# A change to a kernel

A Trainium2 kernel in Tile. Each change is traced through the code before it is run; then its result is given, and at the end why.

## The inputs

From the reference program:

~~~python
D_MODEL = 2048
BATCH = 1
SEQ = 256
DEPTH = 1
MEM_LEN = 256
D_FF = 5632
CONV_CH = 1536
CONV_WIDTH = 31
MLA_HEADS = 12
Q_LORA = 512
KV_LORA = 512
QK_NOPE = 128
QK_ROPE = 64
QK_DIM = QK_NOPE + QK_ROPE
V_HEAD = 128
MEM_HEADS = 4
MEM_HEAD_DIM = 256
N_BRANCH = 3
ROPE_THETA = 10000.0
EPS = 1e-6
Q_BLOCK = 128
IN_SIZES = (2 * CONV_CH, Q_LORA, KV_LORA, QK_ROPE, MEM_HEADS * MEM_HEAD_DIM, N_BRANCH * D_MODEL)
IN_COLS = 2 * CONV_CH + Q_LORA + KV_LORA + QK_ROPE + MEM_HEADS * MEM_HEAD_DIM + N_BRANCH * D_MODEL
kernel_name = "hybrid_gated_conformer_mla_memory_layer"
_first_inputs = setup_inputs
~~~

The reference program's inputs, by name, type and shape:

~~~text
x: float32 [1, 256, 2048]
mem: float32 [1, 256, 2048]
positions: int32 [1, 256]
g_ffn1: float32 [1, 2048]
w_ffn1_gu: float32 [1, 2048, 11264]
w_ffn1_down: float32 [1, 5632, 2048]
g_mix: float32 [1, 2048]
w_in: float32 [1, 2048, 11328]
b_gate: float32 [1, 6144]
conv_w: float32 [1, 31, 1536]
conv_b: float32 [1, 1536]
conv_ln_g: float32 [1, 1536]
conv_ln_b: float32 [1, 1536]
w_conv_out: float32 [1, 1536, 2048]
g_q_a: float32 [1, 512]
w_uq: float32 [1, 512, 2304]
g_kv_a: float32 [1, 512]
w_ukv: float32 [1, 512, 3072]
g_qnorm: float32 [1, 192]
g_knorm: float32 [1, 192]
w_mla_out: float32 [1, 1536, 2048]
g_mem: float32 [1, 2048]
w_mem_kv: float32 [1, 2048, 2048]
g_mqnorm: float32 [1, 256]
g_mknorm: float32 [1, 256]
w_mem_out: float32 [1, 1024, 2048]
w_out: float32 [1, 2048, 2048]
g_ffn2: float32 [1, 2048]
w_ffn2_gu: float32 [1, 2048, 11264]
w_ffn2_down: float32 [1, 5632, 2048]
~~~

## The kernel

This version passes the check below. Parts that the changes do not touch are left out, as marked.

~~~python
import heapq
import math
from contextlib import ExitStack
import numpy as np
import concourse.bass as bass
import concourse.tile as tile
from concourse import mybir
from concourse._compat import with_exitstack
from concourse.masks import make_identity
F32 = mybir.dt.float32
F32R = mybir.dt.float32r
I32 = mybir.dt.int32
AF = mybir.ActivationFunctionType
ALU = mybir.AluOpType
AX = mybir.AxisListType
P = 128
D = 2048
S = 256
D_FF = 5632
CONV_CH = 1536
CONV_W = 31
HEADS = 12
QK_NOPE = 128
QK_ROPE = 64
QK_DIM = 192
MEM_HEADS = 4
MEM_HD = 256
LORA = 512
EPS = 1e-6
ROPE_THETA = 10000.0
CB = 512
NCB = D // CB
PAD = CONV_W - 1
IN_CONV = 0
IN_CQ = 2 * CONV_CH
IN_CKV = IN_CQ + LORA
IN_KPE = IN_CKV + LORA
IN_MQ = IN_KPE + QK_ROPE
IN_GATE = IN_MQ + MEM_HEADS * MEM_HD
MASKED = -1.0e30
MAGIC = float(1.5 * 2.0 ** 23)
NB_GEN = 25
PAIRS = D // (2 * P)
HALF = D_FF // (4 * P)
SEVEN = (0, 2, 4)
N7 = len(SEVEN)
FFN_PLACES = [("raw", 8192)] * 3 + [("h", 8192)] * 3 + [("l", 8192)] * 3 + [("t", 6144), ("th", 6144), ("tl", 6144)]
def split_const(value, widths):
    parts, rest = [], value
    for w in widths:
        e = math.floor(math.log2(abs(rest)))
        q = 2.0 ** (e - w + 1)
        part = math.floor(rest / q) * q
        parts.append(float(part))
        rest -= part
    parts.append(float(np.float32(rest)))
    return parts
def inv_freqs():
    return (ROPE_THETA ** (-np.arange(0, QK_ROPE, 2) / QK_ROPE)).astype(np.float32)
class Layer:
    def __init__(self, ctx, tc, d, out):
        self.tc, self.nc, self.d, self.out = tc, tc.nc, d, out
        pool = lambda **kw: ctx.enter_context(tc.tile_pool(**kw))
        self.cst = pool(name="cst", bufs=1)
        self.gp = pool(name="gp", bufs=NB_GEN)
        self.sp = pool(name="sp", bufs=2)
        self.dp = pool(name="dp", bufs=1, space=bass.MemoryType.DRAM)
        self.accp = pool(name="accp", bufs=4, space=bass.MemoryType.PSUM)
        self.mp = pool(name="mp", bufs=4, space=bass.MemoryType.PSUM)
        self.n = 0
        self.slots = self.rings = self.place_of_g = None
        self.pin_dma = True
        self.clock = 0.0
        self.due = []
        self.pin = True
        self.begun = 0
    def ffn_stage(self):
        names = [t for t, _ in FFN_PLACES]
        order = {t: [i for i, n in enumerate(names) if n == t] for t in dict.fromkeys(names)}
        if self.rings is not None:
            for t, w in (("raw", "raw"), ("h", "wh"), ("l", "wl")):
                last = {i: -1 for i in order[t]}
                for age, j in enumerate(self.rings[w]):
                    if self.where[j] in last:
                        last[self.where[j]] = age
                order[t].sort(key=last.get)
        self.places([n for _, n in FFN_PLACES])
        self.rings, self.place_of_g = order, None
    def mix_stage(self):
        sizes, at, self.where = [], {}, {}
        for i, (t, _) in enumerate(FFN_PLACES):
            if t in ("raw", "h", "l"):
                at[i] = [len(sizes), len(sizes) + 1]
                sizes += [4096] * 2
        for i, js in at.items():
            for j in js:
                self.where[j] = i
        g = [len(sizes) + i for i in range(3)]
        sizes += [4096] * 3
        ring = {"bg": [len(sizes) + i for i in range(3)]}
        sizes += [2048] * 3
        halves = {t: [j for i in self.rings[t] for j in at[i]] for t in ("raw", "h", "l")}
        ring.update(raw=halves["raw"][:4], wh=halves["h"][:5], wl=halves["l"][:5])
# ... lines 104 to 106 left out
    def places(self, sizes):
        if self.slots is not None:
            self.slots.close()
        self.slots = ExitStack()
        self.pools = [self.slots.enter_context(self.tc.tile_pool(name=self.nm("p"), bufs=1)) for _ in sizes]
    def at(self, i, shape, dt, name):
        return self.pools[i].tile([P] + list(shape), dt, tag="p", name=self.nm(name))
    def slot(self, tag, shape, dt, name=None):
        ring = self.rings[tag]
        i = ring.pop(0)
        ring.append(i)
        return self.at(i, shape, dt, name or tag)
    def gen2(self, at, shape, dt=F32, name="g"):
        return self.at(self.place_of_g[at], shape, dt, name)
    def nm(self, s):
        self.n += 1
        return f"{s}_{self.n}"
    def gen(self, shape, dt=F32, name="g"):
        return self.gp.tile([P] + list(shape), dt, tag="gen", name=self.nm(name))
    def const(self, shape, dt=F32, name="c"):
        n = self.nm(name)
        return self.cst.tile(shape, dt, tag=n, name=n)
    def small(self, shape, name="st"):
        return self.sp.tile([P] + list(shape), F32, tag="small", bufs=24, name=self.nm(name))
    def acc(self):
        return self.accp.tile([P, CB], F32, tag="acc", name=self.nm("acc"))
    def misc(self):
        return self.mp.tile([P, CB], F32, tag="misc", name=self.nm("misc"))
    def junk(self):
        return self.sp.tile([P, CB], F32, tag="junk", bufs=2, name=self.nm("junk"))
    def defer(self, chunks, fn):
        self.n += 1
        heapq.heappush(self.due, (self.clock + chunks, self.n, fn))
    def tick(self, chunks):
        self.clock += chunks
        while self.due and self.due[0][0] <= self.clock:
            heapq.heappop(self.due)[2]()
    def until(self, ready):
        while not ready():
            heapq.heappop(self.due)[2]()
    def flush(self):
        self.until(lambda: not self.due)
    def pinned(self, ins, pin=False):
        return self.tc.keep_in_program_order(ins) if pin or self.pin else ins
    def chunk(self, W, k0, kk, c0, N):
        nc = self.nc
        raw = self.slot("raw", [kk, N], F32)
        nc.sync.dma_start(out=raw, in_=W[k0 * P:(k0 + kk) * P, c0:c0 + N].rearrange("(k p) c -> p k c", p=P))
        wh = self.slot("wh", [kk, N], F32R)
        self.pinned(nc.scalar.copy(wh, raw))
        wl = self.slot("wl", [kk, N], F32R)
        self.pinned(nc.vector.tensor_tensor(out=wl, in0=raw, in1=wh.bitcast(F32), op=ALU.subtract))
        return wh, wl
    def linear(self, W, c0, N, xT, nk, ahead=()):
        nc = self.nc
        ps = [self.acc()[:, :N] for _ in range(2)]
        step = max(2, 1024 // N)
        ahead = list(ahead)
        for k0 in range(0, nk, step):
            kk = min(step, nk - k0)
            wh, wl = ahead.pop(0) if ahead else self.chunk(W, k0, kk, c0, N)
            for j in range(kk):
                kt = k0 + j
                xh, xl = xT(kt)
                st, sp = kt == 0, kt == nk - 1
                for tt in range(2):
                    t = slice(tt * P, tt * P + P)
                    nc.tensor.matmul(ps[tt], xh[:, t], wh[:, j, :], start=st, stop=False)
                    nc.tensor.matmul(ps[tt], xl[:, t], wh[:, j, :], start=False, stop=False)
                    nc.tensor.matmul(ps[tt], xh[:, t], wl[:, j, :], start=False, stop=sp)
            self.tick(kk * N / 1024.0)
        return ps
    def rsqrt_mean(self, ss, n, dim, out=None):
        gp = self.nc.gpsimd
        v = self.small([n], "v")
        gp.tensor_scalar(out=v, in0=ss, scalar1=1.0 / dim, scalar2=EPS, op0=ALU.mult, op1=ALU.add)
        r = self.small([n], "r") if out is None else out
        gp.tensor_tensor(out=r, in0=v, in1=self.mhalf[:, :n], op=ALU.pow)
        return r
    def sumsq(self, acc_ap, src, scale=1.0, pin=False):
        j = self.junk()
        shp = src.shape
        n = 1
        for s in shp[1:]:
            n *= s
        self.pinned(self.nc.scalar.activation(out=j[:, :n], in_=src, func=AF.Square, scale=scale,
                                              accum_out=acc_ap), pin)
    def split_from(self, h, l, src, scale=None):
        nc = self.nc
        if scale is None:
            self.pinned(nc.scalar.copy(h, src))
            self.pinned(nc.vector.tensor_tensor(out=l, in0=src, in1=h.bitcast(F32), op=ALU.subtract))
        else:
            self.pinned(nc.scalar.activation(out=h, in_=src, func=AF.Identity, scale=scale))
            self.pinned(nc.vector.scalar_tensor_tensor(out=l, in0=src, scalar=scale, in1=h.bitcast(F32),
                                                       op0=ALU.mult, op1=ALU.subtract))
    def block_T(self, src, gain, delay=0.0, step=0.0):
        nc = self.nc
        t = {"left": 2}
        def piece(j0):
            if j0 == 0:
# ... lines 208 to 211 left out
            for j in range(2):
                for tt in range(2):
                    nc.tensor.transpose(ps[:, j, tt * P:(tt + 1) * P],
                                        src[:, tt, (j0 + j) * P:(j0 + j + 1) * P], self.ident)
            g0 = gain(j0)
            if g0 is None or isinstance(g0, float):
                self.split_from(h[:, j0:j0 + 2, :], l[:, j0:j0 + 2, :], ps, g0)
            else:
                for j in range(2):
                    self.split_from(h[:, j0 + j, :], l[:, j0 + j, :], ps[:, j, :], gain(j0 + j))
            t["left"] -= 1
        for i in range(2):
            if delay + i * step > 0:
                self.defer(delay + i * step, lambda i=i: piece(2 * i))
            else:
                piece(2 * i)
        return t
    def xT_fn(self, blocks):
        def get(kt):
            t = blocks[kt // 4]
            self.until(lambda: t["left"] < 2 - kt % 4 // 2)
            return t["h"][:, kt % 4, :], t["l"][:, kt % 4, :]
        return get
    def stats(self, xs, dim, delay, step=1.0, pin=False, t=None):
        t = {} if t is None else t
        ss = self.small([2, len(xs)], "ss")
        def one(c):
            for tt in range(2):
                self.sumsq(ss[:, tt, c:c + 1], xs[c][:, tt], pin=pin)
        def last():
            t["r"] = self.finish_stats(ss, dim)
        for c in range(len(xs)):
            self.defer(delay + step * c, lambda c=c: one(c))
        self.defer(delay + step * len(xs), last)
        return t
    def get(self, t, key="r"):
        self.until(lambda: key in t)
        return t[key]
    def setup(self):
        nc, d = self.nc, self.d
        self.ident = self.const([P, P], name="ident")
        make_identity(nc, self.ident)
        self.mhalf = self.const([P, 16], name="mhalf")
        nc.gpsimd.memset(self.mhalf, -0.5)
    def load_gains(self, rows, name, eng):
        st, total, spans = self.load_rows(rows, eng)
        return self.turn_rows(st, total, spans, name)
    def load_rows(self, rows, eng):
        total = sum(r.shape[0] // P for r in rows)
        st = self.gen([CB], F32, "rows")
        o, spans = 0, []
        for r in rows:
            n = r.shape[0] // P
            eng.dma_start(out=st[o:o + n, :P], in_=r.rearrange("(n p) -> n p", p=P))
            spans.append((o, n))
            o += n
        return st, total, spans
    def turn_rows(self, st, total, spans, name):
        nc = self.nc
        ps = self.misc()
        self.pinned(nc.tensor.transpose(ps[:, :total], st[:total, :P], self.ident[:total, :total]), name == "gains")
        cols = self.const([P, total], name=name)
        nc.scalar.copy(cols, ps[:, :total])
        return [cols[:, a:a + n] for a, n in spans]
    def load_mixer(self):
        nc, d = self.nc, self.d
        self.rows = self.load_rows(
            [d["g_mix"], d["g_ffn2"], d["conv_ln_g"], d["conv_ln_b"], d["conv_b"], d["g_q_a"],
             d["g_kv_a"], d["g_qnorm"][0:P], d["g_knorm"][0:P], d["g_mqnorm"], d["g_mknorm"]], nc.gpsimd)
        self.taps = []
        for b in range(3):
            st = self.gen([CB], F32, "taps")
            nc.gpsimd.dma_start(out=st[:CONV_W, :], in_=d["conv_w"][:, b * CB:(b + 1) * CB])
            self.taps.append(st)
    def setup_mixer(self):
        nc, d = self.nc, self.d
# ... lines 288 to 294 left out
        for b in range(3):
            st = self.taps[b]
            ps = self.misc()
            for j in range(4):
                self.pinned(nc.tensor.transpose(ps[:, j * CONV_W:(j + 1) * CONV_W], st[:CONV_W, j * P:(j + 1) * P],
                                                self.ident[:CONV_W, :CONV_W]), True)
            nc.vector.tensor_copy(self.cw[:, 4 * b:4 * b + 4, :].rearrange("p a b -> p (a b)"),
                                  ps[:, :4 * CONV_W])
# ... lines 303 to 311 left out
    def rope_tables(self):
# ... lines 313 to 315 left out
        invf = self.const([P, H2], name="invf")
        for i, f in enumerate(inv_freqs()):
            nc.gpsimd.memset(invf[:, i:i + 1], float(f))
        pi_ = self.const([P, 2], I32, name="posi")
        nc.gpsimd.dma_start(out=pi_, in_=d["positions"].rearrange("(t p) -> p t", p=P),
                            )
        pf = self.const([P, 2], name="posf")
        self.pinned(v.tensor_copy(pf, pi_), True)
        W = self.gen([16, 2, H2], F32, "rope")
        a, n1, n2, t, r = (W[:, i] for i in range(5))
# ... lines 326 to 328 left out
        TWO_PI = 2.0 * math.pi
        BIG = 4096.0 * TWO_PI
        def nearest(out, src, per):
            v.tensor_scalar(out=fl(out), in0=fl(src), scalar1=1.0 / per, scalar2=MAGIC, op0=ALU.mult, op1=ALU.add)
            v.tensor_scalar(out=fl(out), in0=fl(out), scalar1=MAGIC, scalar2=None, op0=ALU.subtract)
        def sub(acc, n, c):
            v.scalar_tensor_tensor(out=fl(acc), in0=fl(n), scalar=-c, in1=fl(acc), op0=ALU.mult, op1=ALU.add)
# ... lines 336 to 352 left out
        LIM = 3.1415925
        v.tensor_scalar(out=fl(a), in0=fl(a), scalar1=LIM, scalar2=-LIM, op0=ALU.min, op1=ALU.max)
        sn, cs, hs = W[:, 5], W[:, 6], W[:, 7]
        nc.scalar.activation(out=fl(sn), in_=fl(a), func=AF.Sin)
        nc.scalar.activation(out=fl(hs), in_=fl(a), func=AF.Sin, scale=0.5)
        v.tensor_tensor(out=fl(cs), in0=fl(hs), in1=fl(hs), op=ALU.mult)
        v.tensor_scalar(out=fl(cs), in0=fl(cs), scalar1=-2.0, scalar2=1.0, op0=ALU.mult, op1=ALU.add)
        self.rope = {}
        for nmq in ("g_qnorm", "g_knorm"):
            g = self.const([P, QK_ROPE], name="gr")
            nc.gpsimd.dma_start(out=g, in_=d[nmq][P:QK_DIM].partition_broadcast(P))
            C = self.const([P, 2, QK_ROPE], name="ropeC")
            Sn = self.const([P, 2, QK_ROPE], name="ropeS")
            for half in range(2):
                hs_ = slice(half * H2, (half + 1) * H2)
                ho_ = slice((1 - half) * H2, (2 - half) * H2)
                v.tensor_tensor(out=C[:, :, hs_], in0=cs, in1=g[:, hs_].unsqueeze(1).to_broadcast([P, 2, H2]),
                                op=ALU.mult)
                v.tensor_tensor(out=Sn[:, :, hs_], in0=sn, in1=g[:, ho_].unsqueeze(1).to_broadcast([P, 2, H2]),
                                op=ALU.mult)
            v.tensor_scalar(out=Sn[:, :, 0:H2], in0=Sn[:, :, 0:H2], scalar1=-1.0, scalar2=None, op0=ALU.mult)
            self.rope[nmq] = (C, Sn)
    def pair_chunk(self, W3, pr, cs, seven, step=4):
        nc = self.nc
        ka = slice(2 * pr * P, (2 * pr + 1) * P)
        kb = slice((2 * pr + 1) * P, (2 * pr + 2) * P)
        raw = self.slot("raw", [4, CB], F32)
        def split(src, tags, n, step):
            h = self.slot(tags[0], [n, CB], F32R)
            l = self.slot(tags[1], [n, CB], F32R)
            for o in range(0, n, step):
                r = slice(o, o + step)
                self.pinned(nc.scalar.copy(h[:, r], src[:, r]))
                self.pinned(nc.vector.tensor_tensor(out=l[:, r], in0=src[:, r], in1=h[:, r].bitcast(F32),
                                                    op=ALU.subtract))
            return [(h[:, i], l[:, i]) for i in range(n)]
        if not seven:
            for i, k in enumerate((ka, kb)):
                if step == 1:
                    for g in range(2):
                        self.pinned(nc.sync.dma_start(out=raw[:, 2 * i + g], in_=W3[k, g, cs]), self.pin_dma)
                else:
                    self.pinned(nc.sync.dma_start(out=raw[:, 2 * i:2 * i + 2], in_=W3[k, :, cs]), self.pin_dma)
            return split(raw, "hl", 4, step)
        nc.sync.dma_start(out=raw[:, 0:2], in_=W3[ka, :, cs])
        nc.sync.dma_start(out=raw[:, 2], in_=W3[kb, 1, cs])
        nc.sync.dma_start(out=raw[:, 3], in_=W3[kb, 0, cs])
        t = self.slot("t", [3, CB], F32)
        add = lambda o, x, y: nc.vector.tensor_tensor(out=o, in0=x, in1=y, op=ALU.add)
        add(t[:, 0:2], raw[:, 0:2], raw[:, 1:3])
        add(raw[:, 1], t[:, 0], raw[:, 2])
        add(t[:, 2], raw[:, 1], raw[:, 3])
        b11, t2, b22, b21 = split(raw, "hl", 4, 4)
        t1, t3, t4 = split(t, ("th", "tl"), 3, 3)
        return b11, t2, t1, t3, b21, t4, b22
    def mul(self, ps, x, w, st, sp):
        nc = self.nc
        (xh, xl), (wh, wl) = x, w
        nc.tensor.matmul(ps, xh, wh, start=st, stop=False)
        nc.tensor.matmul(ps, xl, wh, start=False, stop=False)
        nc.tensor.matmul(ps, xh, wl, start=False, stop=sp)
    def seven_forms(self, x, e):
        v = self.nc.vector
        v.tensor_tensor(out=e[:, 0:2], in0=x[:, 1:3], in1=x[:, 0:2], op=ALU.subtract)
        v.tensor_tensor(out=e[:, 2], in0=e[:, 1], in1=x[:, 0], op=ALU.add)
        v.tensor_tensor(out=x[:, 1], in0=x[:, 3], in1=e[:, 2], op=ALU.subtract)
        h = self.gen([7, P], F32R, "xsH")
        l = self.gen([7, P], F32R, "xsL")
        self.split_from(h[:, 0:4], l[:, 0:4], x)
        self.split_from(h[:, 4:7], l[:, 4:7], e)
        f = [(h[:, i], l[:, i]) for i in range(7)]
        return dict(a11=f[0], s3=f[1], a22=f[2], a12=f[3], s7=f[4], s5=f[5], s6=f[6])
    def eight_forms(self, x):
        hl = self.gen([2, 4, P], F32R, "xN")
        self.split_from(hl[:, 0], hl[:, 1], x)
        f = [(hl[:, 0, i], hl[:, 1, i]) for i in range(4)]
        return [[f[0], f[1]], [f[3], f[2]]]
    def pair_forms(self, xn, pr, g, seven):
        nc = self.nc
        ps = self.misc().rearrange("p (j t) -> p j t", j=4)
        o = 2 * (pr % 2)
        for j, (k, tt) in enumerate(((0, 0), (0, 1), (1, 1), (1, 0))):
            nc.tensor.transpose(ps[:, j], xn[:, tt, (o + k) * P:(o + k + 1) * P], self.ident)
        x = self.gen([7, P], F32, "xf")
        for k in range(2):
            nc.scalar.activation(out=x[:, 2 * k:2 * k + 2], in_=ps[:, 2 * k:2 * k + 2], func=AF.Identity,
                                 scale=g[:, 2 * pr + k:2 * pr + k + 1])
        return self.seven_forms(x[:, 0:4], x[:, 4:7]) if seven else self.eight_forms(x[:, 0:4])
    def quad(self, n8, n7, rest=None):
        return dict(F=[self.acc() for _ in range(4)], Q=None, E=None, begun=set(),
                    left=[n8 + n7] * 3 + [n8], done7=0, rest=rest)
    def put(self, q, i, x, w, last):
        self.mul(q["F"][i], x, w, i not in q["begun"], last)
        q["begun"].add(i)
    def eight(self, q, w, f, last=False):
        left = q["left"]
        for i in range(4):
            left[i] -= 1
        todo = [(2 * g + tt, k, g, tt) for k in range(2) for g in range(2) for tt in range(2)]
        for i, k, g, tt in sorted(todo) if last else todo:
            self.put(q, i, f[k][tt], w[2 * k + g], k == 1 and left[i] == 0)
    def seven(self, q, w, f):
        b11, t2, t1, t3, b21, t4, b22 = w
        if q["Q"] is None:
            q["Q"] = [self.misc() for _ in range(4)]
        st = q["done7"] == 0
        q["done7"] += 1
        for i, x, y in ((2, "s5", t1), (3, "s7", t3), (0, "a11", b11), (1, "s6", t2)):
            self.mul(q["Q"][i], f[x], y, st, q["done7"] == N7)
        for i, x, y in ((1, "a22", t4), (0, "a12", b21), (2, "s3", b22)):
            q["left"][i] -= 1
            self.put(q, i, f[x], y, q["left"][i] == 0)
        if q["done7"] == N7:
            self.remainders(q)
            q["done7"], q["Q"] = 0, None
            if q["rest"] is not None:
                q["rest"](q["E"])
    def remainders(self, q):
        nc, v = self.nc, self.nc.vector
        p1, q6, p5, p7 = q["Q"]
        q["E"] = e = [self.gen([2, CB], F32, "E") for _ in range(2)]
        nc.scalar.copy(e[0][:, 0], p1)
        v.tensor_tensor(out=e[0][:, 1], in0=q6, in1=e[0][:, 0], op=ALU.subtract)
        v.tensor_tensor(out=e[1][:, 0], in0=e[0][:, 1], in1=p5, op=ALU.subtract)
        v.scalar_tensor_tensor(out=e[0][:, 1], in0=e[0][:, 1], scalar=-1.0, in1=p7, op0=ALU.mult, op1=ALU.subtract)
        v.tensor_tensor(out=e[1][:, 1], in0=e[1][:, 0], in1=p7, op=ALU.add)
    def run_pairs(self, units, end=None):
        def chunk(n):
            _, pr, seven, _, W3, cs, _, _ = units[n]
            self.begun += 1
            return self.pair_chunk(W3, pr, cs, seven, 1 if self.begun == 1 else 2 if self.begun < 7 else 4)
        w = chunk(0)
        for n, (q, pr, seven, forms, W3, cs, last, after) in enumerate(units):
            q, f = q(), forms(pr)
            if n + 1 < len(units):
                nxt = chunk(n + 1)
            elif end is not None:
                end()
            if seven:
                self.seven(q, w, f)
            else:
                self.eight(q, w, f, last)
            w = nxt
            self.tick(4.0)
            after(q)
    def plain_run(self, W3, cs, blocks, after):
        get = self.xT_fn(blocks)
        def forms(pr):
            r = []
            for k in range(2):
                h, l = get(2 * pr + k)
                r.append([(h[:, tt * P:tt * P + P], l[:, tt * P:tt * P + P]) for tt in range(2)])
            return r
        q = self.lazy(lambda: self.quad(PAIRS, 0))
        return [(q, pr, False, forms, W3, cs, pr == PAIRS - 1, lambda q, pr=pr: after(pr, q)) for pr in range(PAIRS)]
    def mixed_run(self, W3, cs, forms, after):
        q = self.lazy(lambda: self.quad(PAIRS - N7, N7))
        return [(q, pr, pr in SEVEN, forms.__getitem__, W3, cs, pr == PAIRS - 1,
                 lambda q, pr=pr: after(pr, q)) for pr in range(PAIRS)]
    def prepare(self, forms, xs, c, gain, rstd_):
        rstd = self.get(rstd_)
        for tt in range(2):
            self.nc.scalar.activation(out=xs[c][:, tt], in_=xs[c][:, tt], func=AF.Identity, scale=rstd[:, tt:tt + 1])
        for pr in (2 * c, 2 * c + 1):
            forms[pr] = self.pair_forms(xs[c], pr, gain, pr in SEVEN)
    def lazy(self, make):
        got = []
        def get():
            if not got:
                got.append(make())
            return got[0]
        return get
    def ffn(self, W, forms, W_down, load, done, blocks=None, xs=None, gain=None, rstd_=None, between=None):
        nc = self.nc
        W3 = W.rearrange("k (g f) -> k g f", g=2)
        hT = []
        def turn(h):
            t = self.gen([2, 4, P], F32, "hT")
            hT.append(t)
            for pr in range(2):
                ps = self.misc().rearrange("p (j t) -> p j t", j=4)
                for j, (k, tt) in enumerate(((0, 0), (0, 1), (1, 1), (1, 0))):
                    nc.tensor.transpose(ps[:, j], h[:, tt, (2 * pr + k) * P:(2 * pr + k + 1) * P], self.ident)
                nc.scalar.copy(t[:, pr], ps)
        NB = D_FF // CB
        def after(b, pos, q):
            if b == 0 and blocks is not None and PAIRS - 5 <= pos < PAIRS - 1:
                self.prepare(forms, xs, pos - (PAIRS - 5), gain, rstd_)
            if b == NB - 1:
                forms.pop(pos)
                hidden(pos - (PAIRS - 2))
            if pos < PAIRS - 1:
                return
            F, E = q["F"], q["E"]
            if E is None:
                rstd = self.get(rstd_)
            if between is not None and b < 2:
                between[b]()
            sg = self.gen([2, CB], F32, "sg")
            h = self.gen([2, CB], F32, "h")
            for tt in range(2):
                if E is None:
                    nc.scalar.activation(out=sg[:, tt], in_=F[tt], func=AF.Silu, scale=rstd[:, tt:tt + 1])
                else:
                    nc.vector.tensor_tensor(out=sg[:, tt], in0=F[tt], in1=E[0][:, tt], op=ALU.add)
                    nc.scalar.activation(out=sg[:, tt], in_=sg[:, tt], func=AF.Silu)
            for tt in range(2):
                if E is None:
                    nc.vector.scalar_tensor_tensor(out=h[:, tt], in0=F[2 + tt], scalar=rstd[:, tt:tt + 1],
                                                   in1=sg[:, tt], op0=ALU.mult, op1=ALU.mult)
                else:
                    nc.vector.tensor_tensor(out=h[:, tt], in0=F[2 + tt], in1=E[1][:, tt], op=ALU.add)
            if E is not None:
                nc.vector.tensor_tensor(out=h, in0=h, in1=sg, op=ALU.mult)
            self.defer(4.0 * 6 - 1, lambda: turn(h))
        units = []
        for b in range(NB):
            cs = slice(b * CB, (b + 1) * CB)
            then = lambda pos, q, b=b: after(b, pos, q)
            if b == 0 and blocks is not None:
                units += self.plain_run(W3, cs, blocks, then)
            else:
                units += self.mixed_run(W3, cs, forms, then)
        hid = {}
        ys = {}
        def hidden(m):
            half, p = divmod(m, HALF)
            if half not in (0, 2) or m < 0:
                return
            pr = half // 2 * HALF + p
            self.until(lambda: pr // 2 < len(hT))
            x = hT[pr // 2][:, pr % 2]
            hid[pr] = (self.seven_forms(x, self.gen([3, P], F32, "xf")) if p in SEVEN else self.eight_forms(x))
        def rest(g):
            def add(E):
                for c in (0, 1):
                    nc.vector.scalar_tensor_tensor(out=ys[2 * g + c], in0=E[c], scalar=0.5, in1=ys[2 * g + c],
                                                   op0=ALU.mult, op1=ALU.add)
            return add
        runs = ((1, 0), (0, 0), (0, 1), (1, 1))
        q0 = self.lazy(lambda: self.quad(2 * (HALF - N7), 2 * N7, rest(0)))
        q1 = [self.lazy(lambda: self.quad(HALF - N7, N7, rest(1))) for _ in range(2)]
        for r, (g, half) in enumerate(runs):
            V = W_down[:, g * 2 * CB:(g + 1) * 2 * CB].rearrange("k (g f) -> k g f", g=2)
            q = q0 if g == 0 else q1[half]
            units += [(q, half * HALF + p, p in SEVEN, hid.__getitem__, V, slice(0, CB), p == HALF - 1 and r != 1,
                       lambda q, m=r * HALF + p: down(m, q)) for p in range(HALF)]
        def down(m, q):
            r, p = divmod(m, HALF)
            g, half = runs[r]
            if r in (1, 3):
                hid.pop(half * HALF + p)
            hidden(m + 2)
            if r < 2 and p == 0:
                for c in (2 * g, 2 * g + 1):
                    ys[c] = load(c)
            if p < HALF - 1 or r == 1:
                return
            for c in range(2):
                y = ys[2 * g + c]
                for tt in range(2):
                    nc.vector.scalar_tensor_tensor(out=y[:, tt], in0=q["F"][2 * c + tt], scalar=0.5, in1=y[:, tt],
                                                   op0=ALU.mult, op1=ALU.add)
                if r > 1:
                    done(2 * g + c, y)
        return units
    def finish_stats(self, ss, dim):
        s2 = self.small([2], "s2")
        self.nc.vector.tensor_reduce(out=s2, in_=ss, axis=AX.X, op=ALU.add)
        return self.rsqrt_mean(s2, 2, dim)
    def gains(self, name, c):
        g = getattr(self, name)
        return lambda j: g[:, 4 * c + j:4 * c + j + 1]
    def run(self):
# ... lines 627 to 631 left out
        mem_v = d["mem"].rearrange("(t p) c -> p t c", p=P)
        ms, memT, xs, forms = [], [], [], {}
        rmem, rstd = {}, {}
        self.kvd = [self.dp.tile([P, 2, CB], F32, tag=f"kv{c}", name=f"kv{c}") for c in range(NCB)]
        self.ssk = self.const([P, 2, 2, 2], name="ssmk")
        def load_in(to, v, c):
            x = self.gen([2, CB], F32, "x")
            n = CB // 2 if to is ms and c == 0 else CB
            for o in range(0, CB, n):
                self.pinned(nc.sync.dma_start(out=x[:, :, o:o + n], in_=v[:, :, c * CB + o:c * CB + o + n]), True)
            to.append(x)
        def turn_m(c):
            memT.append(self.block_T(ms[c], lambda j: self.g_mem[:, 4 * c + j:4 * c + j + 1], 0.0, 0.1))
        def mem_unit(g, pos, q):
            n = PAIRS * g + pos
            self.pin = False
            self.pin_dma = n < 4
            if n < 3:
# ... lines 650 to 652 left out
            if n == 2:
                self.stats(ms, D, 0.1, 2.0, True, rmem)
            if 3 <= n < 3 + NCB:
                load_in(xs, x_v, n - 3)
            if n == 6:
                self.stats(xs, D, 0.1, 2.0, True, rstd)
            if n in (9, 11, 13, 14):
                self.prepare(forms, xs, {9: 0, 11: 1, 13: 2, 14: 3}[n], self.g_ffn1, rstd)
            if pos < PAIRS - 1:
                return
            r = self.get(rmem)
            kv = []
            for c in range(2):
# ... lines 666 to 676 left out
        turn_m(0)
        W3 = d["w_mem_kv"].rearrange("k (h g f) -> k h g f", h=2, g=2)
        units = []
        for g in range(2):
            units += self.plain_run(W3[:, g], slice(0, CB), memT, lambda pos, q, g=g: mem_unit(g, pos, q))
        xd = [self.dp.tile([P, 2, CB], F32, tag=f"xd{c}", name=f"xd{c}") for c in range(NCB)]
        xd2 = [self.dp.tile([P, 2, CB], F32, tag=f"xe{c}", name=f"xe{c}") for c in range(NCB)]
        xm, bm = [None] * NCB, [None] * NCB
        ahead = []
        def residual(v):
            def load(c):
                x = self.gen([2, CB], F32, "x")
                nc.gpsimd.dma_start(out=x, in_=v(c))
                return x
            return load
        def done1(c, x):
            nc.gpsimd.dma_start(out=xd[c], in_=x)
            xm[c] = x
            bm[c] = self.block_T(x, self.gains("g_mix", c), *((24.0, 2.0) if c < 2 else (1.0, 1.0)))
        def end1():
            self.mix_stage()
            ahead.extend(self.chunk(d["w_in"], k0, 2, CONV_CH, CB) for k0 in (0, 2))
        units += self.ffn(d["w_ffn1_gu"], forms, d["w_ffn1_down"], residual(lambda c: x_v[:, :, c * CB:(c + 1) * CB]),
                          done1, between=(self.load_mixer, self.setup_mixer))
        self.run_pairs(units, end1)
        rstd = self.stats(xm, D, 2.5, 1.0)
        merged = self.mixer(self.xT_fn(bm), rstd, ahead)
        mT = merged
        xs, blocks = [], []
        for c in range(NCB):
            x = self.gen([2, CB], F32, "x1")
            nc.gpsimd.dma_start(out=x, in_=xd[c])
            xs.append(x)
        for c in range(NCB):
            ps = self.linear(d["w_out"], c * CB, CB, self.xT_fn(mT), D // P)
            for tt in range(2):
                nc.vector.tensor_tensor(out=xs[c][:, tt], in0=ps[tt], in1=xs[c][:, tt], op=ALU.add)
            blocks.append(self.block_T(xs[c], self.gains("g_ffn2", c), 1.0, 1.0))
        rstd = self.stats(xs, D, 2.5, 1.0)
        self.ffn_stage()
        for c in range(NCB):
            nc.gpsimd.dma_start(out=xd2[c], in_=xs[c])
        def done2(c, x):
            for tt in range(2):
                nc.scalar.dma_start(out=out_v[:, tt, c * CB:(c + 1) * CB], in_=x[:, tt])
        self.run_pairs(self.ffn(d["w_ffn2_gu"], {}, d["w_ffn2_down"], residual(lambda c: xd2[c]), done2,
                                blocks, xs, self.g_ffn2, rstd))
        self.slots.close()
    def mixer(self, xT, rstd_, ahead):
        nc, d = self.nc, self.d
        W = d["w_in"]
        KT = D // P
# ... lines 729 to 732 left out
        for b in range(3):
            p2 = self.linear(W, CONV_CH + b * CB, CB, xT, KT, ahead if b == 0 else ())
            if b == 0:
                r0 = self.get(rstd_)
                self.rmix = rstd = self.const([P, 2], name="rmix")
                nc.vector.tensor_copy(rstd, r0)
# ... lines 739 to 746 left out
            def piece(j0, a, b):
                ps = self.misc().rearrange("p (j t) -> p j t", j=2)
                for j in range(2):
                    for tt in range(2):
                        nc.tensor.transpose(ps[:, j, tt * P:(tt + 1) * P],
                                            a[:, tt, (j0 + j) * P:(j0 + j + 1) * P], self.ident)
                for j in range(2):
                    ch = 4 * b + j0 + j
                    dst = aT[ch // 3][:, ch % 3, :]
                    nc.scalar.copy(dst[:, PAD:], ps[:, j])
                    nc.scalar.activation(out=ys[ch // 4][:, ch % 4], in_=dst[:, 0:S], func=AF.Identity,
                                         scale=self.cw[:, ch, 0:1], bias=self.cv_b[:, ch:ch + 1])
# ... lines 759 to 766 left out
        def q_head(h, src):
            i, hh = h // 2, h % 2
            sl = slice(hh * MEM_HD, (hh + 1) * MEM_HD)
            for tt in range(2):
                nc.scalar.activation(out=mq[i][:, tt, sl], in_=src[tt], func=AF.Identity, scale=rstd[:, tt:tt + 1])
            self.defer(1.0 + 1.5 * h, lambda: self.head_sumsq(ssq, mq, h))
# ... lines 773 to 797 left out
        omT = self.mem_attention(mq, kv[:2], kv[2:], ssq, self.ssk)
        oT = [{"h": self.gen([4, S], F32R, "oH"), "l": self.gen([4, S], F32R, "oL"), "left": 0} for _ in range(3)]
        merged = [None] * NCB
        gates = {}
        def gate(i, c):
            gates[i, c] = self.gate_block(W, xT, i, c)
        def y_c(c):
            ps = self.linear(d["w_mem_out"], c * CB, CB, self.xT_fn(omT), 8)
            m = merged[c] = self.gen([2, CB], F32, "merged")
            g = gates.pop((2, c))
            for tt in range(2):
                nc.vector.scalar_tensor_tensor(out=m[:, tt], in0=g[:, tt], scalar=1.0, in1=ps[tt],
                                               op0=ALU.add, op1=ALU.mult)
# ... lines 811 to 815 left out
        for pr in range(HEADS // 2):
# ... lines 817 to 820 left out
        def add(c, ps, g):
            for tt in range(2):
                t = self.sp.tile([P, CB], F32, tag="junk", bufs=2, name=self.nm("madd"))
                nc.vector.scalar_tensor_tensor(out=t, in0=g[:, tt], scalar=1.0, in1=ps[tt],
                                               op0=ALU.add, op1=ALU.mult)
                nc.vector.tensor_tensor(out=merged[c][:, tt], in0=t, in1=merged[c][:, tt], op=ALU.add)
# ... lines 827 to 838 left out
    def gate_block(self, W, xT, i, c):
        nc = self.nc
        off = i * D + c * CB
        ps = self.linear(W, IN_GATE + off, CB, xT, D // P)
        bias = self.slot("bg", [CB], F32)
        nc.gpsimd.dma_start(out=bias, in_=self.d["b_gate"][off:off + CB].partition_broadcast(P))
        g = self.gen([2, CB], F32, "gate")
        for tt in range(2):
            nc.vector.scalar_tensor_tensor(out=g[:, tt], in0=ps[tt], scalar=self.rmix[:, tt:tt + 1], in1=bias,
                                           op0=ALU.mult, op1=ALU.add)
            nc.scalar.activation(out=g[:, tt], in_=g[:, tt], func=AF.Tanh, scale=0.5)
        return g
    def latent(self, W, c0, xT, KT, gain):
        nc = self.nc
        ps = self.linear(W, c0, CB, xT, KT)
        c = self.gen([2, CB], F32, "lat")
        for tt in range(2):
            nc.scalar.activation(out=c[:, tt], in_=ps[tt], func=AF.Identity, scale=self.rmix[:, tt:tt + 1])
        t = self.block_T(c, lambda j: gain[:, j:j + 1], 1.0, 1.0)
        rr = self.const([P, 2], name="rlat")
        def norm():
            ss = self.small([2], "ssl")
            for tt in range(2):
                self.sumsq(ss[:, tt:tt + 1], c[:, tt])
            self.rsqrt_mean(ss, 2, LORA, rr)
        self.defer(3.0, norm)
        return t, rr
    def conv(self, aT, ys):
# ... lines 867 to 872 left out
        def channel_mean(tiles):
            t = self.gen([4, S], F32, "lns")
            nc.vector.tensor_tensor(out=t, in0=tiles[0], in1=tiles[1], op=ALU.add)
            nc.vector.tensor_tensor(out=t, in0=t, in1=tiles[2], op=ALU.add)
            nc.vector.tensor_tensor(out=t[:, 0:2], in0=t[:, 0:2], in1=t[:, 2:4], op=ALU.add)
            nc.vector.tensor_tensor(out=t[:, 0], in0=t[:, 0], in1=t[:, 1], op=ALU.add)
            ps = self.misc()
            nc.tensor.matmul(ps[:, :S], self.ones, t[:, 0], start=True, stop=True)
            return ps[:, :S]
        m = self.gen2(0, [4, S], F32, "lnm")
        yT = []
        def centre():
            nc.scalar.activation(out=m[:, 0], in_=channel_mean(ys), func=AF.Identity, scale=1.0 / CONV_CH)
            for y in ys:
                nc.vector.tensor_tensor(out=y, in0=y, in1=m[:, 0:1].to_broadcast([P, 4, S]), op=ALU.subtract)
            self.sq = [self.gen2(1 + i, [4, S], F32, "lnq") for i in range(3)]
            for y, q in zip(ys, self.sq):
                nc.scalar.activation(out=q, in_=y, func=AF.Square)
        def scale():
            nc.scalar.activation(out=m[:, 1], in_=channel_mean(self.sq), func=AF.Sqrt, scale=1.0 / CONV_CH,
                                 bias=self.eps)
            nc.vector.reciprocal(m[:, 2], m[:, 1])
        def third(b):
            y = ys[b]
            nc.vector.tensor_tensor(out=y, in0=y, in1=m[:, 2:3].to_broadcast([P, 4, S]), op=ALU.mult)
            for j in range(4):
                ch = 4 * b + j
                nc.scalar.activation(out=y[:, j], in_=y[:, j], func=AF.Silu, scale=self.ln_g[:, ch:ch + 1],
                                     bias=self.ln_b[:, ch:ch + 1])
            h = self.gen2(1 + 2 * b, [4, S], F32R, "yH")
            l = self.gen2(2 + 2 * b, [4, S], F32R, "yL") if b < 2 else self.gen([4, S], F32R, "yL")
            self.split_from(h, l, y)
            yT.append({"h": h, "l": l, "left": 0})
# ... lines 906 to 910 left out
    def head_sumsq(self, ss, tiles, h):
        i, hh = h // 2, h % 2
        for tt in range(2):
            self.sumsq(ss[:, i, tt, hh:hh + 1], tiles[i][:, tt, hh * MEM_HD:(hh + 1) * MEM_HD])
# ... lines 915 to 927 left out
        def keys(h):
            i, hh = h // 2, h % 2
            hd = slice(hh * MEM_HD, (hh + 1) * MEM_HD)
            for tt in range(2):
                nc.vector.tensor_scalar(out=mk[i][:, tt, hd], in0=mk[i][:, tt, hd], scalar1=rk[:, i, tt, hh:hh + 1],
                                        scalar2=None, op0=ALU.mult)
# ... lines 934 to 970 left out
        def probs(h, t):
            e = t["e"]
            ps = self.misc().rearrange("p (j t) -> p j t", j=2)
            for kt in range(2):
                for tt in range(2):
                    nc.tensor.transpose(ps[:, kt, tt * P:(tt + 1) * P], e[:, 0, tt, kt * P:(kt + 1) * P], self.ident)
            nc.scalar.copy(e[:, 1], ps)
        def values(h, t):
            i, hh = h // 2, h % 2
            e = t["e"]
            o = self.misc().rearrange("p (j t) -> p j t", j=2)
            for dv in range(2):
                c = hh * MEM_HD + dv * P
                for kt in range(2):
                    nc.tensor.matmul(o[:, dv], mv[i][:, kt, c:c + P], e[:, 1, kt], start=kt == 0, stop=kt == 1)
            self.split_from(omT[i]["h"][:, 2 * hh:2 * hh + 2], omT[i]["l"][:, 2 * hh:2 * hh + 2], o)
# ... lines 987 to 992 left out
    def mla_pair(self, pr, cqT, ckvT, krot, sskp, oT):
# ... lines 994 to 1003 left out
        for tt in range(2):
# ... lines 1005 to 1009 left out
            tmp = self.sp.tile([P, 2, QK_ROPE], F32, tag="rt", bufs=2, name=self.nm("rt"))
# ... lines 1011 to 1043 left out
        T = {}
# ... lines 1045 to 1086 left out
        def probs(h):
            e = T["e", h]
            ps = self.misc()
            for j in range(3):
                nc.tensor.transpose(ps[:, j * P:(j + 1) * P], e[:, j * P:(j + 1) * P], self.ident)
            nc.scalar.copy(e[:, 2 * S:2 * S + 3 * P], ps[:, 0:3 * P])
        def values(h):
            e, head = T["e", h], 2 * pr + h
            o = self.misc()[:, :S]
            nc.tensor.matmul(o, rv[:, 0, 1, h], e[:, 2 * S:3 * S], start=True, stop=False)
            nc.tensor.matmul(o[:, P:], rv[:, 1, 1, h], e[:, 3 * S:3 * S + P], start=False, stop=True)
            t = oT[head // 4]
            self.split_from(t["h"][:, head % 4], t["l"][:, head % 4], o)
# ... lines 1100 to 1105 left out
def tile_hybrid_layer(ctx: ExitStack, tc: tile.TileContext, *aps):
    d = {n: a for n, a in zip(_INS, aps)}
    Layer(ctx, tc, {n: a[0] for n, a in d.items()}, aps[len(_INS)][0]).run()
_INS = ["x", "mem", "positions", "g_ffn1", "w_ffn1_gu", "w_ffn1_down", "g_mix", "w_in", "b_gate", "conv_w",
# ... lines 1110 to 1112 left out
_OUTS = [((1, S, D), "float32")]
def kernel(**inputs):
# ... lines 1115 to 1118 left out
    for name in _INS:
        a = np.ascontiguousarray(inputs[name])
        arrays[f"in_{name}_dram"] = a
        args.append(nc.dram_tensor(f"in_{name}_dram", a.shape, mybir.dt.from_np(a.dtype), kind="ExternalInput").ap())
    for i, (shape, dtype) in enumerate(_OUTS):
        dt = mybir.dt.from_np(np.dtype(dtype))
        args.append(nc.dram_tensor(f"out_{i}_dram", shape, dt, kind="ExternalOutput").ap())
# ... lines 1126 to 1130 left out
~~~

## The check

Each version is built for the chip and then run in the instruction-level simulator with its race detector on. The run must end, and the outputs must be finite and agree with the reference within bounds. A version can fail by a data race, a semaphore race, a deadlock, NaN or inf, wrong values, a read of memory that it has not written, or a refusal by the build. The simulator fills memory that was never written with NaN and refuses most reads of bytes that still belong to an earlier tile. Tile gives a tile its slot at its first write; tiles of one tag take their slots in the order in which the code first writes them, while other ready work may be reordered; a deadlock over slots is found when the kernel is built.

## Change 1, to the kernel above

~~~diff
--- before.py
+++ after.py
@@ -40,10 +40,12 @@
 MASKED = -1.0e30
 MAGIC = float(1.5 * 2.0 ** 23)
 NB_GEN = 25
+G4 = (2, 5, 8)
+GUP = (0, 2, 4, 6)
 PAIRS = D // (2 * P)
 HALF = D_FF // (4 * P)
 SEVEN = (0, 2, 4)
-N7 = len(SEVEN)
+SEVEN_UP = (0, 2, 4, 6)
 FFN_PLACES = [("raw", 8192)] * 3 + [("h", 8192)] * 3 + [("l", 8192)] * 3 + [("t", 6144), ("th", 6144), ("tl", 6144)]
 def split_const(value, widths):
     parts, rest = [], value
@@ -411,41 +413,40 @@
         nc.tensor.matmul(ps, xh, wh, start=st, stop=False)
         nc.tensor.matmul(ps, xl, wh, start=False, stop=False)
         nc.tensor.matmul(ps, xh, wl, start=False, stop=sp)
-    def seven_forms(self, x, e):
+    def seven_forms(self, x):
         v = self.nc.vector
-        v.tensor_tensor(out=e[:, 0:2], in0=x[:, 1:3], in1=x[:, 0:2], op=ALU.subtract)
-        v.tensor_tensor(out=e[:, 2], in0=e[:, 1], in1=x[:, 0], op=ALU.add)
-        v.tensor_tensor(out=x[:, 1], in0=x[:, 3], in1=e[:, 2], op=ALU.subtract)
-        h = self.gen([7, P], F32R, "xsH")
-        l = self.gen([7, P], F32R, "xsL")
-        self.split_from(h[:, 0:4], l[:, 0:4], x)
-        self.split_from(h[:, 4:7], l[:, 4:7], e)
-        f = [(h[:, i], l[:, i]) for i in range(7)]
-        return dict(a11=f[0], s3=f[1], a22=f[2], a12=f[3], s7=f[4], s5=f[5], s6=f[6])
+        v.tensor_tensor(out=x[:, 4:6], in0=x[:, 1:3], in1=x[:, 0:2], op=ALU.subtract)
+        v.tensor_tensor(out=x[:, 6], in0=x[:, 5], in1=x[:, 0], op=ALU.add)
+        v.tensor_tensor(out=x[:, 7], in0=x[:, 3], in1=x[:, 6], op=ALU.subtract)
+        h = self.gen([8, P], F32R, "xsH")
+        l = self.gen([8, P], F32R, "xsL")
+        self.split_from(h, l, x)
+        return {n: (h[:, i], l[:, i]) for i, n in enumerate(("a11", "a21", "a22", "a12", "s7", "s5", "s6", "s3"))}
     def eight_forms(self, x):
         hl = self.gen([2, 4, P], F32R, "xN")
         self.split_from(hl[:, 0], hl[:, 1], x)
-        f = [(hl[:, 0, i], hl[:, 1, i]) for i in range(4)]
-        return [[f[0], f[1]], [f[3], f[2]]]
+        return {n: (hl[:, 0, i], hl[:, 1, i]) for i, n in enumerate(("a11", "a21", "a22", "a12"))}
     def pair_forms(self, xn, pr, g, seven):
         nc = self.nc
         ps = self.misc().rearrange("p (j t) -> p j t", j=4)
         o = 2 * (pr % 2)
         for j, (k, tt) in enumerate(((0, 0), (0, 1), (1, 1), (1, 0))):
             nc.tensor.transpose(ps[:, j], xn[:, tt, (o + k) * P:(o + k + 1) * P], self.ident)
-        x = self.gen([7, P], F32, "xf")
+        x = self.gen([8, P], F32, "xf")
         for k in range(2):
             nc.scalar.activation(out=x[:, 2 * k:2 * k + 2], in_=ps[:, 2 * k:2 * k + 2], func=AF.Identity,
                                  scale=g[:, 2 * pr + k:2 * pr + k + 1])
-        return self.seven_forms(x[:, 0:4], x[:, 4:7]) if seven else self.eight_forms(x[:, 0:4])
-    def quad(self, n8, n7, rest=None):
+        return self.seven_forms(x) if seven else self.eight_forms(x[:, 0:4])
+    def quad(self, n8, n7, rest=None, times=1):
         return dict(F=[self.acc() for _ in range(4)], Q=None, E=None, begun=set(),
-                    left=[n8 + n7] * 3 + [n8], done7=0, rest=rest)
+                    left=[(n8 + n7) * times] * 3 + [n8 * times], done7=0, n7=n7, rest=rest)
     def put(self, q, i, x, w, last):
         self.mul(q["F"][i], x, w, i not in q["begun"], last)
         q["begun"].add(i)
     def eight(self, q, w, f, last=False):
         left = q["left"]
+        if isinstance(f, dict):
+            f = [[f["a11"], f["a21"]], [f["a12"], f["a22"]]]
         for i in range(4):
             left[i] -= 1
         todo = [(2 * g + tt, k, g, tt) for k in range(2) for g in range(2) for tt in range(2)]
@@ -458,11 +459,11 @@
         st = q["done7"] == 0
         q["done7"] += 1
         for i, x, y in ((2, "s5", t1), (3, "s7", t3), (0, "a11", b11), (1, "s6", t2)):
-            self.mul(q["Q"][i], f[x], y, st, q["done7"] == N7)
+            self.mul(q["Q"][i], f[x], y, st, q["done7"] == q["n7"])
         for i, x, y in ((1, "a22", t4), (0, "a12", b21), (2, "s3", b22)):
             q["left"][i] -= 1
             self.put(q, i, f[x], y, q["left"][i] == 0)
-        if q["done7"] == N7:
+        if q["done7"] == q["n7"]:
             self.remainders(q)
             q["done7"], q["Q"] = 0, None
             if q["rest"] is not None:
@@ -505,16 +506,16 @@
             return r
         q = self.lazy(lambda: self.quad(PAIRS, 0))
         return [(q, pr, False, forms, W3, cs, pr == PAIRS - 1, lambda q, pr=pr: after(pr, q)) for pr in range(PAIRS)]
-    def mixed_run(self, W3, cs, forms, after):
-        q = self.lazy(lambda: self.quad(PAIRS - N7, N7))
-        return [(q, pr, pr in SEVEN, forms.__getitem__, W3, cs, pr == PAIRS - 1,
+    def mixed_run(self, W3, cs, forms, after, seven=SEVEN):
+        q = self.lazy(lambda: self.quad(PAIRS - len(seven), len(seven)))
+        return [(q, pr, pr in seven, forms.__getitem__, W3, cs, pr == PAIRS - 1,
                  lambda q, pr=pr: after(pr, q)) for pr in range(PAIRS)]
     def prepare(self, forms, xs, c, gain, rstd_):
         rstd = self.get(rstd_)
         for tt in range(2):
             self.nc.scalar.activation(out=xs[c][:, tt], in_=xs[c][:, tt], func=AF.Identity, scale=rstd[:, tt:tt + 1])
         for pr in (2 * c, 2 * c + 1):
-            forms[pr] = self.pair_forms(xs[c], pr, gain, pr in SEVEN)
+            forms[pr] = self.pair_forms(xs[c], pr, gain, pr in GUP)
     def lazy(self, make):
         got = []
         def get():
@@ -572,7 +573,7 @@
             if b == 0 and blocks is not None:
                 units += self.plain_run(W3, cs, blocks, then)
             else:
-                units += self.mixed_run(W3, cs, forms, then)
+                units += self.mixed_run(W3, cs, forms, then, GUP if b in G4 else SEVEN)
         hid = {}
         ys = {}
         def hidden(m):
@@ -582,7 +583,12 @@
             pr = half // 2 * HALF + p
             self.until(lambda: pr // 2 < len(hT))
             x = hT[pr // 2][:, pr % 2]
-            hid[pr] = (self.seven_forms(x, self.gen([3, P], F32, "xf")) if p in SEVEN else self.eight_forms(x))
+            if p not in SEVEN_UP:
+                hid[pr] = self.eight_forms(x)
+                return
+            e = self.gen([8, P], F32, "xf")
+            nc.scalar.copy(e[:, 0:4], x)
+            hid[pr] = self.seven_forms(e)
         def rest(g):
             def add(E):
                 for c in (0, 1):
@@ -590,13 +596,22 @@
                                                    op0=ALU.mult, op1=ALU.add)
             return add
         runs = ((1, 0), (0, 0), (0, 1), (1, 1))
-        q0 = self.lazy(lambda: self.quad(2 * (HALF - N7), 2 * N7, rest(0)))
-        q1 = [self.lazy(lambda: self.quad(HALF - N7, N7, rest(1))) for _ in range(2)]
+        sets = (SEVEN, SEVEN_UP, SEVEN, SEVEN_UP)
+        n7 = [len(t) for t in sets]
+        q0 = self.lazy(lambda: self.quad(HALF - n7[1], n7[1], rest(0)))
+        quads = [self.lazy(lambda r=r: self.quad(HALF - n7[r], n7[r], rest(runs[r][0]))) for r in range(4)]
+        def second():
+            q = quads[1]()
+            if not q.get("second"):
+                q.update(second=True, n7=n7[2])
+                for i in range(4):
+                    q["left"][i] += HALF - n7[2] * (i == 3)
+            return q
+        quads[2] = second
         for r, (g, half) in enumerate(runs):
             V = W_down[:, g * 2 * CB:(g + 1) * 2 * CB].rearrange("k (g f) -> k g f", g=2)
-            q = q0 if g == 0 else q1[half]
-            units += [(q, half * HALF + p, p in SEVEN, hid.__getitem__, V, slice(0, CB), p == HALF - 1 and r != 1,
-                       lambda q, m=r * HALF + p: down(m, q)) for p in range(HALF)]
+            units += [(quads[r], half * HALF + p, p in sets[r], hid.__getitem__, V, slice(0, CB),
+                       p == HALF - 1 and r != 1, lambda q, m=r * HALF + p: down(m, q)) for p in range(HALF)]
         def down(m, q):
             r, p = divmod(m, HALF)
             g, half = runs[r]
~~~

### Trace

1. The diff, in order.
 - Constants: `G4 = (2, 5, 8)`, `GUP` and `SEVEN_UP` (four pairs) are new, and `N7` goes.
 - `seven_forms`: one `[8, P]` tile `x`, and `h`, `l` as `[8, P]` on tag `gen`; the result is a dict with `a21` added.
 - `eight_forms` returns a dict, and `eight` turns a dict into the nested list.
 - `pair_forms`: `xf` becomes `[8, P]`.
 - `quad` gains `times` and stores `n7`; `seven` compares `done7` with `q["n7"]`, which sets how long the four `misc` banks in `q["Q"]` live.
 - `mixed_run` takes `seven`; `prepare` uses `GUP`; `ffn` uses `GUP` for b in `G4`.
 - `hidden`: a new `[8, P]` gen tile, a scalar copy of `hT` into it, then `seven_forms`.
 - Down projection: `sets`, `quads`, `second`; `q0` stays but is never called.

2. Sizes. `[8, P]` F32 is 8*128*4 = 4096 bytes. `[2, CB]` is also 4096 bytes and already uses tag `gen`, so no slot grows.

3. Form algebra. The slots hold x0=(k0,tt0), x1=(k0,tt1), x2=(k1,tt1), x3=(k1,tt0). Old: e0=x1-x0, e1=x2-x1, e2=e1+x0, s3=x3-e2. New: x4, x5 are the same two differences, x6=x5+x0, x7=x3-x6. The names `s7,s5,s6,s3` land on 4,5,6,7. The values agree, and slots 0 to 3 are written before they are read, by the two activations in `pair_forms` or by `nc.scalar.copy(e[:, 0:4], x)`.

4. Does `eight` get the right operands from a dict? Old `[[f0,f1],[f3,f2]]` is k0: a11,a21 and k1: a12,a22. The new list is the same. A seven-form dict also carries `a21`, so pair 6 in a non-G4 block works. `plain_run` still returns a list, which the `isinstance` test leaves alone.

5. Counts for a G4 block: `quad(4, 4)` gives left=[8,8,8,4]. Four sevens take 4 from the first three and four eights take 4 from all, so all reach 0 at pair 7, an eight. Start and stop flags fit. For other blocks `quad(5, 3)` gives [8,8,8,5], as before.

6. Down counts. `quads[1]` is `quad(7, 4)`: left=[11,11,11,7], zero after run 1. `second` then adds 11,11,11,8, right for three sevens and eight eights. Stop is thus set at the end of run 1 although the sums go on with start=False. The Trainium skill's PSUM page says `last_mm` has no observable effect and the bits stay set, so the hardware values add up. Whether the simulator objects is not shown by these lines; it comes late in any case.

7. How long are the `misc` banks held? `mp` has bufs=4, and `q["Q"] = [self.misc() for _ in range(4)]` takes all four. They are written first at pair 0 and read last in `remainders`, run when `done7 == q["n7"]`. With n7=3 that is at pair 4. With n7=4 it is at pair 6. Question: does other code ask for `misc` between pair 4 and pair 6?

8. `after` ends with `self.defer(4.0 * 6 - 1, lambda: turn(h))`. It runs at pos 7 of block b-1, after that unit's tick, at clock T. The due time is T+23. In block b, `self.tick(4.0)` follows each unit: pos 0 gives T+4, pos 3 T+16, pos 4 T+20, pos 5 T+24. So `turn` is emitted just after unit 5 and before unit 6. In an n7=3 block the remainders stand at pos 4, before it, and the banks can be freed. In b=2, 5 and 8 they stand at pos 6, after it.

9. Does an earlier `until` pull `turn` forward? `self.until(lambda: pr // 2 < len(hT))` is first reached at b == NB-1 = 10. In ffn1, the `self.get(rstd_)` inside `after` runs only if E is None, which does not hold for mixed blocks, and `between` acts at b 0 and 1 only. For b=1's hidden tile nothing printed moves its `turn`, so it comes after pos 5 of b=2.

10. Could reordering resolve this? The transposes in `turn` write a fifth `misc` tile and must wait for a Q bank. Unit 6's matmuls do not read anything of `turn`, so they may be placed ahead of the stalled transposes. The pair-6 products into Q can then complete. What remains is the read-out.

11. The read-out: `q["E"] = e = [self.gen([2, CB], F32, "E") ...]`, then `nc.scalar.copy(e[0][:, 0], p1)`. This is the first write of a `gen` tile. `turn` has, earlier in the code, `t = self.gen([2, 4, P], F32, "hT")`, first written by `nc.scalar.copy(t[:, pr], ps)`. Tiles of one tag are first written in code order, so E[0] cannot take its slot until hT does. hT's first write reads `ps`. `ps` needs a misc bank. All four banks wait: p1 for the copy into e[0], q6 for the subtract that needs e[0], p5 and p7 for later steps of that chain. The ring is closed: hT copy, ps bank, release of p1, E[0] first write, hT copy.

12. Would a free `gen` slot help? No: the ring comes from order within the tag plus the four banks, whatever the free count out of 25. All four releases sit behind E.

13. Remaining places. In the down projection, run 1 also holds Q to p=6, but the turn of b=10 is due at T+23, in run 0 after p=5, where run 0's Q ended at p=4. Run 3 has n7=4, and `done1` at the end of run 2 defers `block_T` pieces by 24, which is due after p=5 of run 3, inside the Q span. The lines of `block_T` that allocate are partly left out, so that second case is only likely. `hidden` uses no misc. The number of live gen tiles also rises a little (pair 6 takes h and l instead of one `xN`); no total is formed.

14. Weighing. The forms, counts and sizes are right, so wrong values do not come first. The slot cycle in b=2 of ffn1 is fixed by code order and does not depend on timing. It should be met while the kernel is being built, as a deadlock over slots. The forecast is a deadlock.

Verdict before the run: it deadlocks (chance of passing: 5 in 100).

### Result

The version deadlocked.

~~~text
DeadlockException: Deadlock detected!
Tile misc_343_1902 (needed by I-1903, InstMatmult from kernel.py::536) is waiting for a slot of tag 'misc' of pool 'mp' (bufs=4); all of that tag's slots are held by misc_314_1700, misc_315_1701, misc_316_1702, misc_317_1703.
Tile acc_360_1999 (needed by I-2025, InstMatmult from kernel.py::413) is waiting for a slot of tag 'acc' of pool 'accp' (bufs=4); all of that tag's slots are held by acc_307_1689, acc_308_1690, acc_309_1691, acc_310_1692.
Tile t_380_2106 (needed by I-2107, InstTensorTensor from kernel.py::403) is waiting for a slot of tag 'p' of pool 'p_12' (bufs=1); all of that tag's slots are held by t_371_2038.
Tile raw_390_2177 (needed by I-2178, InstDMACopy from kernel.py::397) is waiting for a slot of tag 'p' of pool 'p_4' (bufs=1); all of that tag's slots are held by raw_376_2074.
Tile raw_396_2221 (needed by I-2222, InstDMACopy from kernel.py::397) is waiting for a slot of tag 'p' of pool 'p_5' (bufs=1); all of that tag's slots are held by raw_379_2102.
Tile th_374_2046 (needed by I-2048, InstTensorCopy from kernel.py::387) is waiting for a slot of tag 'p' of pool 'p_13' (bufs=1); all of that tag's slots are held by th_354_1961.
Tile h_377_2077 (needed by I-2079, InstTensorCopy from kernel.py::387) is waiting for a slot of tag 'p' of pool 'p_7' (bufs=1); all of that tag's slots are held by h_352_1957.
Tile raw_399_2252 (needed by I-2253, InstDMACopy from kernel.py::399) is waiting for a slot of tag 'p' of pool 'p_3' (bufs=1); all of that tag's slots are held by raw_385_2142.
Tile h_386_2145 (needed by I-2147, InstTensorCopy from kernel.py::387) is waiting for a slot of tag 'p' of pool 'p_6' (bufs=1); all of that tag's slots are held by h_372_2042.
If the tiles on a line above must be live at the same time, raise bufs= for their tag or give some of them another tag.
  line 1141, in kernel: with tile.TileContext(nc) as tc:
~~~

## Trying a fix

Steps 8 to 11 found it: `misc_343_1902` at line 536 is a tile of `turn`, emitted after pair 5, and `misc_314_1700` to `misc_317_1703` are the four `Q` banks held to pair 6. Step 13's likely second case in run 3 is mended too.

~~~diff
--- before.py
+++ after.py
@@ -566,5 +566,5 @@
             if E is not None:
                 nc.vector.tensor_tensor(out=h, in0=h, in1=sg, op=ALU.mult)
-            self.defer(4.0 * 6 - 1, lambda: turn(h))
+            self.defer(4.0 * 7 - 1, lambda: turn(h))
         units = []
         for b in range(NB):
@@ -708,5 +708,5 @@
             nc.gpsimd.dma_start(out=xd[c], in_=x)
             xm[c] = x
-            bm[c] = self.block_T(x, self.gains("g_mix", c), *((24.0, 2.0) if c < 2 else (1.0, 1.0)))
+            bm[c] = self.block_T(x, self.gains("g_mix", c), *((25.0, 2.0) if c < 2 else (1.0, 1.0)))
         def end1():
             self.mix_stage()
~~~

The due times T+27, and T+25 with T+27 for `block_T`, fall between the ticks T+24 and T+28, so that code comes after pair 6's `remainders` and the banks can be freed. Risks: `gen` reaches 25 of 25 at the end of block 9 (12 forms, 9 `hT`, 2 `E`, `sg`, `h`), left-out lines may hold more, and run 2 accumulates after run 1's stop. The count fits, so a pass is likelier. Chance of passing: 77 in 100.

The patched version stopped with an error in the simulator.

~~~text
RuntimeError: I-5309: start=False matmul into acc_834_4889 outside an open accumulation group in that PSUM bank (none started, already stopped, or the data belongs to another group): missing start=True?
~~~

### A second try, on top of the first

The first try's cause held: the kernel now builds past the slot ring, and a second fault, which the deadlock hid, shows. The message refuses a start=False matmul of I-5309 into `acc_834_4889` as outside an open group. `quads[1]` is `quad(7, 4)`, so `left` is [11, 11, 11, 7]. Run 1 takes 4 sevens and 7 eights from it, all four entries reach 0 at p=10, and `eight` closes each bank with stop=True. `second` then adds 11, 11, 11, 8, but `begun` holds every bank, so run 2 goes on with start=False into closed groups. Change 1 set this off by splitting the count that `q0` held. The repair has to supply both runs' total, 22, 22, 22, 15, before run 1, while `n7` still goes from 4 to 3.

~~~diff
--- before.py
+++ after.py
@@ -599,14 +599,11 @@
         sets = (SEVEN, SEVEN_UP, SEVEN, SEVEN_UP)
         n7 = [len(t) for t in sets]
-        q0 = self.lazy(lambda: self.quad(HALF - n7[1], n7[1], rest(0)))
+        q0 = self.lazy(lambda: dict(self.quad(2 * HALF - n7[1] - n7[2], n7[1] + n7[2], rest(0)), n7=n7[1]))
         quads = [self.lazy(lambda r=r: self.quad(HALF - n7[r], n7[r], rest(runs[r][0]))) for r in range(4)]
         def second():
-            q = quads[1]()
-            if not q.get("second"):
-                q.update(second=True, n7=n7[2])
-                for i in range(4):
-                    q["left"][i] += HALF - n7[2] * (i == 3)
+            q = q0()
+            q["n7"] = n7[2]
             return q
-        quads[2] = second
+        quads[1:3] = [q0, second]
         for r, (g, half) in enumerate(runs):
             V = W_down[:, g * 2 * CB:(g + 1) * 2 * CB].rearrange("k (g f) -> k g f", g=2)
~~~

After run 1 the counts stand at 11, 11, 11, 8, so no bank is stopped there, and run 2's 3 sevens and 8 eights bring all to 0 at its last eight. `second` runs only for run 2's units, after run 1 has reset `done7` and `Q`, so setting `n7` again is harmless. No tile is added. The build already passed; what remains is a value or race fault that the early stop hid, which looks unlikely. Chance of passing: 90 in 100.

The patched version passed the check.

The build passing and then the run confirm the later `turn` and the count over both runs; the patched version was not run on a chip. The first try removes the slot ring. The second only moves the stop flag of run 1, so by the PSUM page it changes no value on a chip and answers the check alone. Blocks with three sevens did not need the later due time, so `turn` gives up one unit of earliness there. The move from 24.0 to 25.0 rests on left-out lines of `block_T` and is not proven alone. `quads` still builds two entries that are replaced.

## Why change 1 failed

First writes within a tag keep code order, a rule stated with the check. So work that needs a bank of a full tag, and whose first write in another tag reads that bank and precedes the first write in that other tag behind which all the full tag's releases sit, closes a ring. With three sevens, `remainders` stood in unit 4, before `turn`, and that protected the passing kernel.

The runs showed a second rule: the simulator takes this kernel's matmuls with start=False only inside an open accumulation group, and their stop=True closes the group. Before the change one count in `q0` covered both runs on those banks, so stop came only at the end of the second.

For that second fault the Trainium skill's PSUM page bears on a chip: `last_mm` has no observable effect and the written-bits stay set, so by that page the sums would still add up, and only the checker objects.

On a chip. The build stops while the instructions are being ordered, so no program exists and nothing reaches a chip.

The trace in hindsight. The forecast of a deadlock was right. Steps 7, 8 and 11 decided it, and they hold. Step 10's guess that pair 6's products still complete gains support: `th_354_1961`, emitted after `misc_343_1902`, already holds the single `th` place, so pair 6's `th` had been released. Step 13's second ring, in run 3, rested on left-out `block_T` lines and was never run without its mend. Step 6 left open whether the simulator objects to the early stop; it does, and the deadlock had hidden that. So step 14's word that the counts are right does not hold for the check: in the down projection they closed the group a run too early.

To carry over. When a change keeps all banks of a tag held for more units, list the deferred work that falls inside the longer span, and check whether it needs that tag and whether the release waits behind its first write in another tag. When a change splits a count that decides stop, check that it reaches zero only with the last matmul of the accumulation group in each bank.
